# A change to a kernel

A Trainium2 kernel in Tile. Each change is traced through the code before it is run; then its result is given, and at the end why.

## The inputs

From the reference program:

~~~python
D_MODEL = 1024
BATCH = 1
SEQ = 512
DEPTH = 1
DEC_BATCH = 8
DEC_SEQ = 1
PAST_LEN = 2048
PAGE_SIZE = 128
HEAD_DIM = 64
ROPE_DIM = HEAD_DIM // 4
ROPE_THETA = 500000.0
DSWA_GROUPS = ((128, 1), (512, 4), (2048, 16))
HEADS_PER_GROUP = 4
N_GROUPS = len(DSWA_GROUPS)
A_HEADS = N_GROUPS * HEADS_PER_GROUP
A_QKV = A_HEADS * HEAD_DIM
A_OUT = HEADS_PER_GROUP * HEAD_DIM
BAND = 128
M_HEADS = 4
M_INNER = D_MODEL
M_DK = M_INNER // M_HEADS
M_DV = M_INNER // M_HEADS
CONV_W = 4
M_CHUNK = 64
D_FF = -(-(8 * D_MODEL) // (3 * 256)) * 256
PLE_DIM = 256
EPS = 1e-6
NEG = -1e30
OFF_AQ = 0
OFF_AK = OFF_AQ + A_QKV
OFF_AV = OFF_AK + A_QKV
OFF_MQ = OFF_AV + A_QKV
OFF_MK = OFF_MQ + M_INNER
OFF_MV = OFF_MK + M_INNER
OFF_MO = OFF_MV + M_INNER
OFF_MI = OFF_MO + M_INNER
OFF_MF = OFF_MI + M_HEADS
OFF_GA = OFF_MF + M_HEADS
OFF_GB = OFF_GA + D_MODEL
IN_COLS = OFF_GB + D_MODEL
kernel_name = 'dilated_swa_mlstm_hybrid_step'
~~~

The reference program's inputs, by name, type and shape:

~~~text
x_prompt: float32 [1, 512, 1024]
x_sample: float32 [8, 1, 1024]
cache_kv_w128: float32 [1, 8, 128, 2, 4, 64]
cache_kv_w512: float32 [1, 8, 512, 2, 4, 64]
cache_kv_w2048: float32 [1, 8, 2048, 2, 4, 64]
state_conv: float32 [1, 8, 3, 2048]
state_C: float32 [1, 8, 4, 256, 256]
state_n: float32 [1, 8, 4, 256]
state_m: float32 [1, 8, 4]
p_prompt: float32 [1, 1, 512, 256]
p_sample: float32 [1, 8, 1, 256]
norm_mix: float32 [1, 1024]
w_in: float32 [1, 1024, 8456]
conv_w: float32 [1, 4, 2048]
conv_b: float32 [1, 2048]
b_igate: float32 [1, 4]
b_fgate: float32 [1, 4]
mh_norm: float32 [1, 4, 256]
w_proj_a: float32 [1, 256, 1024]
w_proj_b: float32 [1, 1024, 1024]
w_out: float32 [1, 1024, 1024]
norm_ffn: float32 [1, 1024]
w_gate: float32 [1, 1024, 2816]
w_up: float32 [1, 1024, 2816]
w_down: float32 [1, 2816, 1024]
norm_ple: float32 [1, 1024]
w_ple_gate: float32 [1, 1024, 1024]
w_ple_proj: float32 [1, 256, 1024]
norm_final: float32 [1024]
~~~

## The kernel

This version passes the check below. Parts that the changes do not touch are left out, as marked.

~~~python
import bisect
from contextlib import ExitStack
from itertools import cycle
import numpy as np
import concourse.bass as bass
from concourse import mybir
F32 = mybir.dt.float32
F32R = mybir.dt.float32r
AF = mybir.ActivationFunctionType
ALU = mybir.AluOpType
AX = mybir.AxisListType
PSUM = bass.MemoryType.PSUM
DRAM = bass.MemoryType.DRAM
TP, TS = 512, 8
# ... lines 15 to 18 left out
NFF = 22
# ... lines 20 to 29 left out
        sb = ctx.enter_context(tc.tile_pool(name="sb", bufs=1))
# ... lines 31 to 34 left out
PAR = {
    "A": dict(LIM=1.8, SLACK=1.5, THIN=0.8, BIAS=0.3, EVLIM=2.0, PLIM=0.3),
    "B": dict(LIM=0.8, SLACK=0.51, THIN=0.8, BIAS=0.24, EVLIM=1.97, PLIM=0.01),
    "C": dict(LIM=1.59, SLACK=0.52, THIN=0.8, BIAS=0.02, EVLIM=2.16, PLIM=0.5),
    "D": dict(LIM=1.28, SLACK=1.14, THIN=0.8, BIAS=0.32, EVLIM=1.71, PLIM=0.38),
}
class Clock:
    LAT = dict(pe=0.25, act=0.17, dve=0.15, pool=0.15)
    WINDOW = 3.413
    def __init__(self):
        self.t = dict(pe=0.0, act=0.0, dve=0.0, pool=0.0, sp=0.0, hw=0.0, dma=0.0)
        self.slot, self.count, self.wr, self.rd = {}, {}, {}, {}
        self.thin, self.table = 0.0, None
        self.held = []
        self.end, self.busy, self.slow = self.WINDOW, 0.0, 1.0
    def keys(self, ap):
        n = ap.tensor.name
        k = self.slot.get(n, n)
        if k[0] != "pp":
# ... lines 54 to 61 left out
        self.slot[tile.tensor.name] = (tag, i % bufs)
        return tile
    def cost(self, eng, op, out, aps, args):
# ... lines 65 to 86 left out
        per = dict(tensor_tensor=0.00235, tensor_scalar=0.0037,
# ... lines 88 to 106 left out
    def last(self, d, k, eng):
        return max((t for e, t in d.get(k, {}).items() if e != eng), default=0.0)
    def start(self, eng, outs, ins):
        s = self.t[eng]
        for x in ins:
            for k in self.keys(x):
                s = max(s, self.last(self.wr, k, eng))
        for x in outs:
            for k in self.keys(x):
                s = max(s, self.last(self.wr, k, eng), self.last(self.rd, k, eng))
# ... lines 117 to 132 left out
    def emit(self, eng, op, args, kw):
        aps = [x for x in list(args) + list(kw.values()) if hasattr(x, "tensor")]
        outs = [aps[0]]
        if "accum_out" in kw:
            outs.append(kw["accum_out"])
        if op == "tensor_tensor_reduce":
            outs.append(args[-1])
# ... lines 140 to 155 left out
    def ready(self, x):
        return max(self.last(self.wr, k, None) for k in self.keys(x))
    def idle(self, tag, i, bufs):
        k = (tag, i % bufs)
        return max(self.last(self.wr, k, None), self.last(self.rd, k, None))
class Engine:
    def __init__(self, ck, name, e):
        self.ck, self.name, self.e = ck, name, e
    def __getattr__(self, op):
        fn = getattr(self.e, op)
        def call(*args, **kw):
            fn(*args, **kw)
            self.ck.emit(self.name, op, args, kw)
        return call
def _body(nc, a, const, sb, psp, drp):
# ... lines 171 to 179 stand in the diff
        w = WIDTH.get(tag, 520)
        if tag in used:
            used[tag] += 1
        return ck.new(sb.tile(list(shape or (128, w)), dt, name=name, tag=tag, bufs=NB[tag]), tag, NB[tag])
    def small(n, name):
        return tl("sm" if n <= 4 else "sm48", name, (128, n))
    def pair():
        used["pp"] += 1
        return ck.new(psp.tile([128, 2, 512], F32, name="pp", tag="pp", bufs=2), "pp", 2)
    def bank(shape=(128, 512)):
        used["b1"] += 1
        return ck.new(psp.tile(list(shape), F32, name="b1", tag="b1", bufs=4), "b1", 4)
    def f(x):
        return x.bitcast(F32)
    def p2(x):
        return x.rearrange("p (a b) -> p a b", a=2)
    def free(n, tag):
        used[tag] -= n
    P = dict(PAR["A"])
    def on(engs, *tiles, lim=None, **rooms):
        engs = engs.split()
        def ok():
            for tag, n in rooms.items():
                if tag in used and used[tag] + n > NB[tag]:
                    return False
            now = ck.t["pe"]
            for tag, n in rooms.items():
                i = ck.count.get(tag, 0)
                if any(ck.idle(tag, i + j, NB[tag]) > now + P["SLACK"] for j in range(n)):
                    return False
            if engs[0] == "pe":
                t = now
            else:
                t = min(ck.t[e] for e in engs)
                if t > now + (P["LIM"] if lim is None else lim):
                    return False
                t = max(t, now) + 0.1
            return all(ck.ready(x) <= t for x in tiles)
        return ok
    class Cycle:
        def __init__(self, tags):
            self.tags, self.i = tags, 0
        def next(self, n):
            return [self.tags[(self.i + k) % len(self.tags)] for k in range(n)]
# ... lines 224 to 226 left out
    class Procs:
        def __init__(self):
            self.evs, self.live = [], []
        def spawn(self, gen, first=False):
            (self.evs if first else self.live).append([None, gen])
        def run(self):
            for q in (self.evs, self.live):
                for p in list(q):
                    while p[0] is None or p[0]():
                        try:
                            p[0] = next(p[1])
# ... lines 238 to 240 left out
    pr = Procs()
    idle = [0]
    def stall():
        t = ck.t["pe"]
        feed()
        pr.run()
# ... lines 247 to 253 left out
    def store(dst, src, then=None):
# ... lines 255 to 259 left out
        pr.spawn(g())
    def pick(names, op, out, ins):
        def end(n):
            aps = [out] + ins
            s, cost = ck.start(n, [out], ins), ck.cost(n, op, out, aps, ())
            if ck.shares(n, op, aps):
                s, _ = ck.port(s, cost)
            return s + cost + (P["BIAS"] if n == "dve" else 0.0)
        return min(names, key=end)
    ENG = dict(act=S_, dve=V, pool=G_)
# ... lines 270 to 279 left out
        V.scalar_tensor_tensor(dst, x, sc, y, op0=op0, op1=op1)
# ... lines 281 to 292 left out
    def split(hi, lo, src, scale=None):
        if scale is None:
# ... lines 295 to 297 left out
        if pick(("act", "dve"), "tensor_scalar", hi, [src]) == "act":
            S_.activation(hi, src, AF.Copy, scale=scale)
        else:
            V.tensor_scalar(hi, src, scale, None, op0=ALU.mult)
        stt(lo, src, scale, f(hi), ALU.mult, ALU.subtract)
    def hl(src, tag, name, scale=None, w=520):
        hi = tl(tag, name + "h", (128, w), F32R)
        lo = tl(tag, name + "l", (128, w), F32R)
        split(hi, lo, src, scale)
        return hi, lo
    jobs, order = [], []
    order_pos = [0]
    copies = []
    for g, w in enumerate(WINS):
        for b in range(8):
            for r0 in range(0, w - 1, 256):
                copies.append((g, b, r0, min(w - 1, r0 + 256)))
    copies.reverse()
    def cache_copy():
        if copies:
            g, b, r0, r1 = copies.pop()
            SP.dma_start(a[f"kvout{g}"][b, r0:r1], a[f"cache{g}"][b, r0 + 1:r1 + 1])
    def job(chunks, rhs, evac, M=128, group=None, half=None, keep=None):
        j = dict(chunks=chunks, rhs=rhs, evac=evac, M=M, keep=keep, halves=(0, 1) if half is None else (half,), nk=sum(c[2] for c in chunks), i=0)
        jobs.append(j)
        if group is None:
            order.extend((j, c) for c in range(len(chunks)))
        return j
    def group(js):
        n = max(len(j["chunks"]) for j in js)
        for c in range(n):
            order.extend((j, c) for j in js if c < len(j["chunks"]))
    PRODS = {1: ("11", "B11"), 2: ("12", "B21"), 3: ("S4", "B22"), 4: ("22", "T4"), 5: ("S1", "T1"),
             6: ("S2", "T2"), 7: ("S3", "T3")}
    WLAST = {"11": 5, "12": 4, "21": 5, "22": 6}
    def wino(src, rhs, evac, nk=4, early=False):
        j = dict(src=src, rhs=rhs, evac=evac, nk=nk, raw={}, ps={}, tags=wraws[0], p5=not early,
                 seq=(1, 5, 2, 6, 3, 7, 4) if early else (1, 2, 6, 5, 3, 7, 4))
        j["load"] = {0: ("11",), 1: ("21", "22"), 2: ("12",)} if early else {0: ("11",), 1: ("12",), 2: ("21", "22")}
        order.extend((j, c) for c in range(7))
    def product(j, n, engs="dve", *tiles, **kw):
        return lambda: n in j["ps"] and on(engs, j["ps"][n], *tiles, lim=P["EVLIM"], **kw)()
    def pieces(t0, t1, tags, out, lim=None, there=None):
        (b11, b12), (b21, b22) = ([t[:, s] for s in HS] for t in (t0, t1))
        p = {}
        out.append(p)
        def part(x, *names):
            yield on("act dve", x, lim=lim)
            w = [tl(next(tags), "piece", (128, 520), F32R) for _ in names]
            if len(w) == 1:
                w = [w[0][:, s] for s in HS]
            split(*w, x)
            for n, s in zip(names, HS):
                p[n] = tuple(w) if len(names) == 1 else (w[0][:, s], w[1][:, s])
        yield on("dve pool", t0, lim=lim, z=2)
        ta, tb = tl("z", "ta", (128, 520)), tl("z", "tb", (128, 520))
        (s1, s3), (s2, s4) = ([t[:, s] for s in HS] for t in (ta, tb))
        sub(s1, b12, b11)
        yield from part(b11, "B11")
        if there:
            yield from part(s1, "T1")
            yield there
        yield on("dve pool", t1, lim=lim)
        sub(s3, b22, b12)
        yield from part(t1, "B21", "B22")
        yield on("dve pool", ta, lim=lim)
        add(s2, s3, b11)
        yield on("dve pool", tb, lim=lim)
        sub(s4, b21, s2)
        if there:
            yield from part(tb, "T2", "T4")
            yield from part(s3, "T3")
        else:
            yield from part(ta, "T1", "T3")
            yield from part(tb, "T2", "T4")
        free(2, "z")
# ... lines 374 to 378 left out
            V.tensor_tensor(out, x, j["ps"][n], op=ALU.add)
# ... lines 380 to 401 left out
    def onto(j, a, b, half=False):
        a0, a1 = (a[:, s] for s in HS)
        b0 = b[:, HS[0]]
        left = [2]
        def into(x, y):
            yield on("dve pool", x, y)
            add(x, x, y)
            left[0] -= 1
            if not left[0]:
                free(1, "y")
        def sum_up():
            yield product(j, 1, "dve", a)
            if half:
                stt(a0, j["ps"][1], 0.5, a0, ALU.mult, ALU.add)
            else:
                V.tensor_tensor(a0, a0, j["ps"][1], op=ALU.add)
        yield product(j, 1, "act dve", y=1)
        uv = tl("y", "uv")
        u, v = (uv[:, s] for s in HS)
        if half:
            S_.activation(u, j["ps"][1], AF.Copy, scale=0.5)
        else:
            copy(u, j["ps"][1])
        yield from sum_up()
        free(1, "b1")
        yield from plus(j, 2, a0, a0, half)
        yield from plus(j, 6, u, u, half)
        yield from plus(j, 5, v, u, half)
        pr.spawn(into(a1, v))
        pr.spawn(into(b, uv))
        yield from plus(j, 3, a1, a1, half)
        yield from plus2(j, 7, b, half)
        yield from plus(j, 4, b0, b0, half)
        yield lambda: not left[0]
# ... lines 436 to 438 left out
    def dma_chunk():
# ... lines 440 to 449 left out
        src, _, n = j["chunks"][ci]
# ... lines 451 to 454 left out
        raw = tl("raw", "raw", (128, 4, 128))
# ... lines 456 to 498 left out
    def split_chunk():
        c = split_at[0]
        j, ci = order[c]
        if "src" in j:
            split_at[0] += 1
            raw = j["raw"][PRODS[j["seq"][ci]][0]]
# ... lines 505 to 514 left out
        raw = raws.pop(c)[:, :n, :M]
        hi = tl(next(keeptags) if key else "hi", "whi", (128, 4, 128), F32R)
        lo = tl(next(keeptags) if key else "lo", "wlo", (128, 4, 128), F32R)
# ... lines 518 to 521 left out
    def feed(force=False):
        while split_at[0] < min(len(order), order_pos[0] + 3):
# ... lines 524 to 528 left out
            raw = weights_in(c)
# ... lines 530 to 536 left out
    def dense_to(end):
        for c in range(order_pos[0], end):
# ... lines 539 to 549 left out
            src, k0, n = j["chunks"][ci]
# ... lines 551 to 574 left out
        order_pos[0] = end
    def wino_product(j, ci, c):
# ... lines 577 to 582 left out
        ps = bank()[:, :TH]
# ... lines 584 to 587 left out
        hi, lo = parts.pop(c)
        r, nk = j["r"], j["nk"]
# ... lines 590 to 608 left out
    gmix, gffn, gple, gfin = (par[:, 8 * i:8 * i + 8] for i in range(4))
# ... lines 610 to 622 left out
    HS = [slice(h * TH, h * TH + TH) for h in range(2)]
# ... lines 624 to 651 left out
    def gate_rows(gt):
# ... lines 653 to 655 left out
        V.tensor_scalar(gt, gt, gbias, None, op0=ALU.add)
        ig = gt[0:4]
        lf, fz, ab, ez, nz = (rows4(n) for n in ("lf", "fz", "ab", "ez", "nz"))
        bcs, uu, cm, mt, wkr = (rows4(n) for n in ("bcs", "uu", "cm", "mt", "wkr"))
        bcs, uu, cm, wkr = (t[:, :TP] for t in (bcs, uu, cm, wkr))
# ... lines 661 to 664 left out
        S_.activation(ez, ab, AF.Exp, scale=-1.0)
        yield on("dve", ez)
        V.tensor_scalar(ab, ez, 2.0, None, op0=ALU.add)
# ... lines 668 to 671 left out
        V.tensor_tensor(nz, ez, ab, op=ALU.mult)
        yield on("dve")
        V.tensor_tensor(ez, nz, nz, op=ALU.mult)
# ... lines 675 to 680 left out
        V.scalar_tensor_tensor(ab, ab, 1.0, nz, op0=ALU.add, op1=ALU.mult)
        V.tensor_scalar(fz, fz, 0.0, None, op0=ALU.min)
# ... lines 683 to 689 left out
        V.tensor_tensor_scan(cm, uu, uu, 0.0, op0=ALU.max, op1=ALU.max)
# ... lines 691 to 724 left out
    def ev_rope(kind, g, i):
        def gen(ps):
            yield on("dve", rC, rS, ps, lim=P["EVLIM"], z=1)
            z = tl("z", "z")
            sw = tl("sw", "sw")
            V.stream_shuffle(p2(sw), ps, SW)
            V.tensor_tensor(p2(z), ps, p2(rC), op=ALU.mult)
            free(1, "pp")
            yield on("dve pool", sw)
            mul(sw, sw, rS)
            yield on("dve pool", sw, z)
            add(z, z, sw)
            if g == 0:
                yield on("act dve", z, G=2)
                hi, lo = (tl("G", "qk"[kind] + x, (128, TP), F32R) for x in "hl")
                split(hi, lo, z[:, :TP])
                attn[kind, g, i] = hi, lo
            else:
                yield on("act dve", z, G=1)
                t = tl("G", "qk"[kind] + "r", (128, TP))
                copy(t.rearrange("p (r j) -> p r j", r=4), z[:, :TP].rearrange("p (j r) -> p r j", r=4))
                attn[kind, g, i] = t,
            G_.tensor_copy((qs, ks)[kind][:, i, g], z[:, TP:])
            if kind == 1:
                yield on("sp", z)
                SP.dma_start(a["kT"][2 * g + i], z)
            free(1, "z")
        return gen
    def ev_va(g, i):
        def gen(ps):
            yield on("act dve", ps, lim=P["EVLIM"], z=1)
            z = tl("z", "z")
            copy(p2(z), ps)
            free(1, "pp")
            G_.tensor_copy(vs[:, i, g], z[:, TP:])
            yield on("sp", z)
            SP.dma_start(a["vT"][2 * g + i], z)
            yield on("pe", z, cstA, b1=1, G=1)
            v = tl("G", "v", (128, 4, 128))
            bk = bank((128, 4, 128))
            for b in range(4):
                PE.transpose(bk[:, b], z[:, b * 128:(b + 1) * 128] if g == 0 else z[:, b:TP:4], ident)
            free(1, "z")
            yield on("act dve", bk)
            copy(v, bk)
            free(1, "b1")
            attn[2, g, i] = v
# ... lines 772 to 784 left out
    def ev_conv(h, w, dt):
        m = 8 * w + 2 * h + dt
        def gen(ps):
            if w == 0 and dt == 1:
                pr.spawn(load_wkb(h))
            yield on("act dve", ps, lim=P["EVLIM"], zc=1, yc=1)
            zc = tl("zc", "zc")
            y = tl("yc", "yc")
            zs = zc[:, ZO:ZC].rearrange("p (b j) -> p b j", j=4)
            copy(p2(zc[:, 3:523]), ps)
            free(1, "pp")
            G_.memset(zc[:, 0:3], 0.0)
            G_.tensor_copy(zs[:, :, 0:3], cst_s[:, m])
            G_.tensor_copy(zs[:, :, 3], zc[:, TP + 3:TP + 11])
            yield on("act", zc)
            S_.activation(y, zc[:, 0:ZC - 3], AF.Identity, scale=cw[:, m, 0:1], bias=cw[:, m, 4:5])
            for j in range(1, 4):
                yield on("dve", y)
                stt(y, zc[:, j:j + ZC - 3], cw[:, m, j:j + 1], y, ALU.mult, ALU.add)
            yield on("act", y)
            G_.tensor_copy(convo[:, m, 0:3], zc[:, TP:TP + 3])
            G_.tensor_copy(convo[:, m, 3:27].rearrange("p (b j) -> p b j", j=3), zs[:, :, 1:4])
            S_.activation(zc[:, 0:ZC - 3], y, AF.Tanh, scale=0.5)
            yield on("dve", zc)
            stt(y, zc[:, 0:ZC - 3], 1.0, y, ALU.add, ALU.mult)
            free(1, "zc")
            sc = (0.5, 1.0 / 32)[w]
            yield on("act dve", y, G=2)
            ml["qk"[w], h, dt] = hl(y[:, :TP], "G", "m" + "qk"[w], scale=sc, w=512)
            G_.tensor_scalar(qkm[:, h, w, dt], y[:, ZO:ZC - 3:4], sc, None, op0=ALU.mult)
            if w == 0:
                free(1, "yc")
            else:
# ... lines 818 to 823 left out
                yield on("pe", kw, b1=1, WK=2)
                hi = tl("WK", "kwh", (128, 4, 128), F32R)
                lo = tl("WK", "kwl", (128, 4, 128), F32R)
# ... lines 827 to 829 left out
                free(1, "yc")
# ... lines 831 to 834 left out
        return gen
    def ev_vm(h, vt):
        def gen(ps):
            yield on("act dve", ps, lim=P["EVLIM"], z=1)
            z = tl("z", "z")
            copy(p2(z), ps)
            free(1, "pp")
            G_.tensor_copy(vm[:, h, vt], z[:, TP:])
            if vt == 0:
                yield on("pe", z, b1=1, G=4)
                ml["vt", h] = [tuple(tl("G", n, (128, 2, 256), F32R) for n in ("vmh", "vml")) for _ in range(2)]
            else:
                yield lambda: ("vt", h) in ml
                yield on("pe", z, b1=1)
            bk = bank((128, 4, 128))
            for s in range(4):
                PE.transpose(bk[:, s], z[:, s * 128:(s + 1) * 128], ident)
            free(1, "z")
            yield on("act dve", bk)
            for q, (hi, lo) in enumerate(ml["vt", h]):
                c = slice(128 * vt, 128 * vt + 128)
                split(hi[:, :, c], lo[:, :, c], bk[:, 2 * q:2 * q + 2])
            free(1, "b1")
            ml["v", h, vt] = True
        return gen
    def ev_tanh(tag, key, scaled=True):
        room = {tag: 1} if tag in used else {}
        def gen(ps):
            if tag in ("P1", "P2"):
                yield lambda: ("loads", 3) in flag
            if scaled:
                yield on("act", ps, lim=P["EVLIM"], **room)
                t = tl(tag, "th", (128, 520))
                S_.activation(p2(t), ps, AF.Tanh, scale=0.5)
                free(1, "pp")
            else:
                yield lambda: "r0" in flag
                yield on("dve", rb, lim=P["EVLIM"], **room)
                t = tl(tag, "th", (128, 520))
                V.tensor_tensor(p2(t), ps, p2(rb), op=ALU.mult)
                free(1, "pp")
                yield on("act", t)
                S_.activation(t, t, AF.Tanh, scale=0.5)
            ml[key] = t
        return gen
    oas = const.tile([128, 2, 8], F32, name="oas")
    oaf = {}
    def attn_unit(i, lay, blk, P, o_sb, st):
        qs_ = slice(blk * 128, blk * 128 + 128)
        if lay == 0:
            k0 = max(0, blk - 1)
            n = (blk - k0 + 1) * 128
            parts = [(0, slice(k0 * 128, k0 * 128 + n), 0, n)]
            mask = cstA[:, C_M0 + 256 - n:C_M0 + 256]
            vals = [(0, k) for k in range(k0, blk + 1)]
# ... lines 890 to 894 left out
        ops = [t for g, *_ in parts for c in (0, 1) for t in attn[c, g, i]]
        nmx = st[:, 0, :, blk]
        for hh in range(2):
# ... lines 898 to 909 left out
            V.tensor_tensor_reduce(P[:, hh, :n], sc[:, :n], mask, 1.0, -3.0e38, ALU.add, ALU.max,
# ... lines 911 to 913 left out
        for hh in range(2):
            yield on("act", st)
            S_.activation(P[:, hh, :n], P[:, hh, :n], AF.Exp, scale=0.125, bias=nmx[:, hh:hh + 1],
                          accum_out=st[:, 1, hh, blk:blk + 1])
        nb = len(vals)
        yield on("pe", P, b1=1, y=1)
        pt = tl("y", "pt", (128, 2, 2, 128))
        bk = bank((128, 2, 2, 128))
        for hh in range(2):
            for b in range(nb):
                PE.transpose(bk[:, hh, b], P[:, hh, b * 128:(b + 1) * 128], ident)
        free(1, f"P{1 + blk % 2}")
# ... lines 926 to 937 left out
        yield on("act dve", o)
        copy(o_sb[:, blk], o)
        free(1, "b1")
        done[i] = done.get(i, 0) + 1
        if done[i] == 8:
            free(11, "G")
    done = {}
    def one(n, name):
# ... lines 946 to 952 stand in the diff
                tag = f"P{1 + blk % 2}"
                yield on("pe", attn[0, 0, i][0], **{tag: 1})
                P = tl(tag, "P", (128, 2, 256))
                pr.spawn(attn_unit(i, lay, blk, P, o_sb[lay], st[lay]))
        yield lambda: done.get(i, 0) == 8
        yield on("dve", *st, y=1)
        E = tl("y", "E", (128, 512))
        V.tensor_copy(E.rearrange("p (j r) -> p j r", r=4), ident.unsqueeze(2).to_broadcast([128, 128, 4]))
# ... lines 961 to 973 left out
        V.tensor_reduce(nat.rearrange("p q c h -> p (q c h)"), t.rearrange("p (a r) -> p a r", r=4),
                        axis=AX.X, op=ALU.add)
# ... lines 976 to 988 left out
        for lay in range(2):
            V.tensor_tensor(ex[:, lay], ex[:, lay], nm, op=ALU.mult)
# ... lines 991 to 998 left out
        for lay, w in enumerate((ex[:, 0], w1.rearrange("p h r -> p r h"))):
            yield on("dve", w1)
            x = o_sb[lay].rearrange("p b (h d) -> p b h d", h=2)
            V.tensor_tensor(x, x, w.unsqueeze(3).to_broadcast([128, 4, 2, 64]), op=ALU.mult)
        free(1, "b1")
        yield on("pe", *o_sb, b1=2)
        bks = [bank((128, 4, 128)) for lay in range(2)]
        for lay in range(2):
# ... lines 1007 to 1013 stand in the diff
        V.tensor_tensor(ofv, bks[1].rearrange("p r j -> p j r"), ofv, op=ALU.add)
        free(2, "b1")
        oaf[i] = of
    def attn_sample():
        dq = drp.tile([8, 3, 2, 128], F32, name="dq")
        for j in range(2):
            yield on("pe", qs, b1=1, y=1)
            bk = bank((8, 3, 128))
# ... lines 1022 to 1032 left out
        def load(g, bp, kv):
            t = tl("S", "kvb", (128, 2, 256))
# ... lines 1035 to 1037 left out
        def load_q(g, bp):
            t = tl("S", "qb", (128, 2, 256))
# ... lines 1040 to 1042 left out
        yield on("sp", dq, S=4)
        nxt = (load(*seq[0], 0), load_q(*seq[0]))
        for n, (g, bp) in enumerate(seq):
            kb, qb = nxt
            if n + 1 < len(seq):
                yield on("sp", S=2)
# ... lines 1049 to 1052 left out
            V.tensor_reduce(sall[:, g, 2 * bp:2 * bp + 2], kb.rearrange("p b (h d) -> p b h d", h=4),
                            axis=AX.X, op=ALU.add)
            free(2, "S")
        yield on("sp", S=3)
# ... lines 1057 to 1060 left out
        V.tensor_tensor(pqv, qs, ks, op=ALU.mult)
# ... lines 1062 to 1085 left out
        V.tensor_reduce(mx[0:32], scf, axis=AX.X, op=ALU.max)
        V.tensor_scalar(mx[0:32], mx[0:32], -0.125, None, op0=ALU.mult)
        yield on("act", mx)
        S_.activation(scf, scf, AF.Exp, scale=0.125, bias=mx[0:32], accum_out=den[0:32])
# ... lines 1090 to 1112 left out
        V.tensor_tensor(twv, ow, vs, op=ALU.mult)
        free(1, "b1")
        V.tensor_reduce(oas, twv.rearrange("p i g b -> p i b g"), axis=AX.X, op=ALU.add)
        for bp in range(4):
            yield on("pe", *vb, b1=1)
            pv = bank((128, 2, 2, 2))
            for b in range(2):
                for i in range(2):
                    c = (2 * bp + b) * 4 + 2 * i
                    yield on("pe", pT)
                    yield lambda: ck.t["pe"] > ck.thin + P["THIN"]
# ... lines 1124 to 1127 left out
            free(3, "S")
            if bp < 3:
                yield on("sp", S=3)
# ... lines 1131 to 1139 left out
    def mlstm_sample(h):
        yield lambda: all(("k", h, dt) in ml for dt in range(2)) and "rows" in flag
        yield on("pe", qkm, b1=1, S=1)
        bk = bank((8, 2, 2, 128))
        rows = tl("S", "mrows", (8, 2, 256))
# ... lines 1145 to 1153 left out
        free(1, "S")
# ... lines 1155 to 1159 left out
        def load_qk(b):
            qb, kb = tl("P1", "qb", (128, 2, 256)), tl("P2", "kb", (128, 2, 256))
# ... lines 1162 to 1164 left out
        def load_c(b):
            ct = tl("S", "ct", (128, 2, 256))
# ... lines 1167 to 1213 left out
        V.tensor_tensor(nn, nn, tv, op=ALU.add)
# ... lines 1215 to 1228 left out
    def mlstm_prompt(h):
# ... lines 1230 to 1251 left out
        S_.activation(emb, emb, AF.Exp, scale=-1.0)
# ... lines 1253 to 1294 left out
        for vt in range(2):
# ... lines 1296 to 1311 left out
            hm = tl("hm", "hm")
# ... lines 1313 to 1334 left out
        hi, lo = (tl("y", "sqh" + x, (128, 512), F32R) for x in "hl")
# ... lines 1336 to 1339 left out
        PE.matmul(bk, onesr, hi, start=True, stop=False)
        PE.matmul(bk, onesr, lo, start=False, stop=True)
# ... lines 1342 to 1345 left out
        def sample_part():
# ... lines 1347 to 1351 left out
            S_.activation(da[:, TP:], dns[:, 0:8], AF.Square, scale=EPS ** 0.5)
# ... lines 1353 to 1373 left out
        free(2, "hm")
        free(2, "cm")
# ... lines 1376 to 1380 left out
    X0, X = (lambda: xs0), (lambda: xs)
    def j_w(m, evac):
        job(std("w_in", m), X, evac)
# ... lines 1384 to 1389 left out
    def j_mo(h, vt):
        j_w(42 + 2 * h + vt, ev_tanh("OB", ("og", h, vt)))
    group([job([(a["wg"][:, 0:4], 0, 4), (a["wg"][:, 4:8], 4, 4)], X0, ev_gates, M=36, group=1),
           job(std("w_in", 42), X0, ev_tanh("OB", ("og", 0, 0), False), group=1)])
    for m in (1, 2):
        job(std("w_in", 42 + m), X0, ev_tanh("OB", ("og", m // 2, m % 2), False))
    n_pre = len(order)
# ... lines 1397 to 1415 left out
    RING = ("zc", "yc", "P1", "P2")
# ... lines 1417 to 1419 left out
    n_win = len(order)
    SP.dma_start(par, a["par"])
    xr = [tl("G", f"xr{k}") for k in range(KD)]
# ... lines 1423 to 1436 left out
    X0T = ["WK"] * 4 + ["S"] * 5 + ["P1"] * 2 + ["P2"] * 2 + ["cm"] * 2 + ["hm"]
    x0tags = iter(X0T)
    def prep():
        for k in range(KD):
            yield on("act dve", xr[k], par)
            parts = [tl(next(x0tags), "x0", (128, 520), F32R) for _ in range(2)]
            split(*parts, xr[k], gmix[:, k:k + 1])
            xs0.append(parts)
    def renorm(src, gain, tag, out):
        for k in range(KD):
# ... lines 1447 to 1449 left out
            pr.spawn(norm_parts(t, tag, out))
    def norm_parts(t, tag, out):
        yield on("act dve", t)
        out.append(hl(t, tag, "xn"))
        free(1, "y")
    def first_norm():
# ... lines 1456 to 1466 left out
        yield from renorm(xr, gmix, "X", xs)
        free(8, "G")
        yield lambda: order_pos[0] >= n_pre
        for t in X0T:
            free(1, t)
    pr.spawn(prep())
    pr.spawn(first_norm())
# ... lines 1474 to 1480 left out
    for c in "apm":
        if c == "a":
            pr.spawn(chain(attn_prompt(0), attn_prompt(1)))
        elif c == "p":
            pr.spawn(chain(*[mlstm_prompt(h) for h in range(4)]))
        else:
            pr.spawn(ms())
    oa = []
    def mk_oa():
        yield lambda: 1 in oaf and "oas" in flag and "state3" in flag
        for i in range(2):
            yield on("act dve", oaf[i], WK=2)
            hi = tl("WK", "oah", None, F32R)
            lo = tl("WK", "oal", None, F32R)
            split(hi[:, :TP], lo[:, :TP], oaf[i])
            split(hi[:, TP:], lo[:, TP:], oas[:, i])
            oa.append((hi, lo))
    mhh = const.tile([128, 8], F32, name="mhh")
    V.tensor_scalar(mhh, mh, 0.5, None, op0=ALU.mult)
    obp, mixp = [], []
    def mk_ob():
        yield lambda: all((n, 3, t) in ml for n in ("q", "k", "v", "kw") for t in range(2))
        tags = iter(["G"] * 21 + ["S"] * 5 + ["hm"] * 2)
        for h in range(4):
            yield lambda: ("ob", h) in ml
            og = [ml["og", h, vt] for vt in range(2)]
            for vt in range(2):
                yield on("act", og[vt])
                k = 2 * h + vt
# ... lines 1510 to 1516 stand in the diff
            ta = ml["g", 0, m]
            yield on("dve", ta, lim=P["EVLIM"])
            V.scalar_tensor_tensor(p2(ta), p2(ta), 1.0, ps, op0=ALU.add, op1=ALU.mult)
            free(1, "pp")
            flag["ta", m] = True
        return gen
    def ev_pb(q):
        def mixed(t, m):
# ... lines 1525 to 1532 left out
        def gen(j):
            yield product(j, 1, "act dve", y=2)
            uv, c = tl("y", "uv"), tl("y", "c")
            yield from rows(j, c, uv)
            pr.spawn(mix_pieces(c, uv, q), first=True)
            yield from mixed(c, 2 * q)
            yield from rows_more(j, uv)
            yield from mixed(uv, 2 * q + 1)
        return gen
    def mix_pieces(c, uv, q):
        second = lambda: ("mix", 2 * q + 1) in flag
        yield lambda: ("mix", 2 * q) in flag and (q == 3 or second()) and (q == 0 or order_pos[0] >= n_gates[0])
        yield from pieces(c, uv, mixtags, mixp, None, second if q == 3 else None)
# ... lines 1546 to 1550 left out
    wok["cA"] = lambda: "scores" in flag and "oas" in flag and ("ns", 3) in ml and 1 in oaf
    wok["WK"] = lambda: order_pos[0] >= n_pa
    def j_pa(m):
        job([(a["w_pa"][m], 0, 2)], OA, ev_pa(m))
    j_pa(0)
    j_pa(1)
    for q in range(4):
# ... lines 1558 to 1560 left out
        n_pa = len(order)
        wino(pair_src("w_pb", q), lambda: obp, ev_pb(q))
# ... lines 1563 to 1566 left out
        if q == 1:
            n_gates.append(len(order))
    hres, xs2, xs3 = [], [], []
    ssq = {}
    def add_sq(x, name, w=520):
        yield on("act pool", x, y=1)
        sq = tl("y", "sq")[:, :w]
        square(sq, x)
        yield on("dve pool", sq)
        n, acc = ssq.get(name, (0, sq))
        if n:
            add(acc, acc, sq)
            free(1, "y")
        ssq[name] = n + 1, acc
# ... lines 1581 to 1584 left out
    def ev_out(q):
        def gen(j):
            ht = [xres.pop(m) for m in (2 * q, 2 * q + 1)]
            yield from onto(j, *ht, half=True)
            for m, t in zip((2 * q, 2 * q + 1), ht):
                load_xres(m + 4)
                hres.append(t)
                yield on("act dve", t)
                xs2.append(hl(t, "G", "x2", scale=gffn[:, m:m + 1]))
                yield from add_sq(t, "r2")
        return gen
    def load_xres(m):
        if m < 8:
            xres[m] = tl("OB", "h1")
            SP.dma_start(xres[m], xT[:, m])
    wraws[0] = Cycle(["WK"] * 4 + ["rp"] * 2 + ["cA", "cB"])
    for q in range(4):
# ... lines 1602 to 1608 stand in the diff
    NPRE = 3
    def ev_gate(j):
        def gen(ps):
            yield lambda: "r2" in flag
            yield on("dve", rb, lim=P["EVLIM"], y=1)
            sg = tl("y", "sg")
            V.tensor_tensor(p2(sg), ps, p2(rb), op=ALU.mult)
            free(1, "pp")
            yield on("act", sg)
            S_.activation(sg, sg, AF.Silu)
            sgs[j] = sg
        return gen
    def ev_up(j):
        def gen(ps):
            yield lambda: j in sgs
            yield on("dve", sgs[j], ps, lim=P["EVLIM"], hf=1)
            us = hid_tile()
            V.tensor_tensor(p2(us), ps, p2(sgs.pop(j)), op=ALU.mult)
            free(1, "pp")
            free(1, "y")
            yield on("dve pool", us, rb)
            mul(us, us, rb)
            hf.append(us)
        return gen
    def ev_gu(j):
        yield product(j, 1, "act dve", y=2)
        uv, sg = tl("y", "uv"), tl("y", "sg")
        yield from rows(j, sg, uv)
        yield on("act", sg)
        S_.activation(sg, sg, AF.Silu)
        yield from rows_more(j, uv)
        yield on("dve pool", uv, sg, hf=1)
        t = hid_tile()
# ... lines 1642 to 1663 stand in the diff
        if n < NPRE:
            js = [job(std("w_gate", n), X2, ev_gate(n), group=1), job(std("w_up", n), X2, ev_up(n), group=1)]
            if n == 0:
                group(js)
            else:
                for q in js:
                    group([q])
# ... lines 1671 to 1692 stand in the diff
    def load_pe():
        for k in range(2):
            yield on("sp", z=1)
# ... lines 1696 to 1702 stand in the diff
            yield on("act dve", ps)
            t = tl(next(ppttags), "ppt", (128, 520))
            copy(p2(t), ps)
            free(1, "pp")
            ppt[m] = t
        return gen
    sq_last = [], []
    def gained(m, hm):
        yield on("act", hm, lim=0.0)
        S_.activation(hm, hm, AF.Copy, scale=gfin[:, m:m + 1])
    def ev_pg(m, h):
        def gen(ps):
            ps = ps[:, h]
            yield lambda: "r3" in flag
            yield on("dve", rb, lim=P["EVLIM"], z=1)
            gs = tl("z", "gs3")[:, :TH]
            V.tensor_tensor(gs, ps, rb[:, HS[h]], op=ALU.mult)
            free(1, "pp")
            yield on("act", gs)
            S_.activation(gs, gs, AF.Tanh, scale=0.5)
            if m == 7:
                S_.activation(warm, eps_t, AF.Sqrt)
            yield on("dve", gs, ppt[m])
            stt(gs, gs, 1.0, ppt[m][:, HS[h]], ALU.add, ALU.mult)
            hm = hres[m][:, HS[h]]
            yield on("dve", gs)
            stt(hm, gs, 0.5, hm, ALU.mult, ALU.add)
            free(1, "z")
            if m < 6:
                yield from add_sq(hm, ("r4", h), TH)
                pr.spawn(gained(m, hm))
            else:
                yield on("dve", hm, y=1)
                sq = tl("y", "sql")[:, :TH]
                V.tensor_tensor(sq, hm, hm, op=ALU.mult)
                sq_last[h].append(sq)
                yield on("dve", hm)
                V.tensor_scalar(hm, hm, gfin[:, m:m + 1], None, op0=ALU.mult)
        return gen
    def last_norm(h):
# ... lines 1743 to 1754 left out
        S_.activation(rl, bk[:, :TH], AF.Sqrt, scale=1.0 / 1024, bias=eps_t)
        yield on("dve", rl)
        V.reciprocal(rl, rl)
        free(1, "b1")
        for m in range(8):
            yield on("dve pool", rl, hres[m])
            hm = hres[m][:, HS[h]]
            mul(hm, hm, rl)
# ... lines 1763 to 1769 stand in the diff
        for m in range(8):
            job(std("w_pg", m), X3, ev_pg(m, h), half=h, keep=("pg", m))
            if h == 0 and m + 2 < 8:
                job([(a["w_pp"][m + 2], 0, 2)], PEI, ev_pp(m + 2))
    pr.spawn(mk_oa())
    pr.spawn(mk_ob())
    dense_to(n_win)
    P.update(PAR["B"])
    dense_to(n_out - 30)
# ... lines 1779 to 1782 left out
    pr.spawn(xres_ahead())
    dense_to(n_out)
    P.update(PAR["C"])
    SP.dma_start(a["conv"], convo)
    SP.dma_start(a["n"], nout)
    def norm2():
        yield from next_norm("r2")
        tags = iter(["X"] * 16 + ["S"] * 5 + ["hm"] * 2 + ["P1"] * 2 + ["P2"] * 2 + ["cm"])
        for k in range(4):
            yield on("dve", rb, y=2)
            ts = [tl("y", "xn") for _ in range(2)]
            for t, q in zip(ts, (k, k + 4)):
                V.scalar_tensor_tensor(t, hres[q], gffn[:, q:q + 1], rb, op0=ALU.mult, op1=ALU.mult)
# ... lines 1796 to 1805 stand in the diff
    rb2 = tl("y", "rb2")
    for h in range(2):
        pr.spawn(last_norm(h))
    dense_to(len(order))
    while pr.evs or pr.live:
        stall()
    while copies:
        cache_copy()
def _rope():
    c = np.zeros((2, 128, 520), np.float32)
    half = 8
    inv = np.power(500000.0, -np.arange(half, dtype=np.float64) / half).astype(np.float32)
    pos = np.concatenate([np.arange(512), np.full(8, 2048)]).astype(np.float32)
    ang = (pos[:, None] * inv[None, :]).astype(np.float32).astype(np.float64)
    cos, sin = np.cos(ang).T.astype(np.float32), np.sin(ang).T.astype(np.float32)
# ... lines 1821 to 1827 left out
def _consts():
    c = np.zeros((128, 640), np.float32)
    d = np.zeros((128, C_N), np.float32)
    qi, kj = np.arange(128)[:, None], np.arange(128)[None, :]
    neg = np.float32(-1e30)
    c[:, C_M0:C_M0 + 128] = np.where(kj >= qi, 0, neg)
    c[:, C_M0 + 128:C_M0 + 256] = np.where(kj <= qi, 0, neg)
    c[:, C_M12:C_M12 + 128] = np.where(kj <= qi, 0, neg)
    c[:, C_M12 + 128:C_M12 + 256] = np.where((kj <= qi) & ((qi - kj) % 4 == 0), 0, neg)
    d[:, C_R4:C_R4 + 4] = qi % 4 == np.arange(4)
    d[:, C_Z:C_Z + 224] = np.arange(224) == 96 + qi // 4
    c[:, C_ID:C_ID + 128] = np.eye(128)
# ... lines 1840 to 1846 left out
def _tiles(w, nk=4):
    K, N = w.shape
    t = w.reshape(K // (128 * nk), nk, 128, N // 128, 128)
    return np.ascontiguousarray(t.transpose(3, 0, 2, 1, 4))
def _layout(i):
    d = {}
    x = np.concatenate([i["x_prompt"][0], i["x_sample"][:, 0]], 0)
    d["xT"] = np.ascontiguousarray(x.reshape(520, 8, 128).transpose(2, 1, 0))
    p = np.concatenate([i["p_prompt"][0, 0], i["p_sample"][0, :, 0]], 0)
    d["pT"] = np.ascontiguousarray(p.reshape(520, 2, 128).transpose(2, 1, 0))
    par = np.zeros((128, 152), np.float32)
    for n, name in enumerate(("norm_mix", "norm_ffn", "norm_ple", "norm_final")):
        par[:, 8 * n:8 * n + 8] = i[name].reshape(8, 128).T
    cwb = np.concatenate([i["conv_w"][0], i["conv_b"]], 0)
# ... lines 1861 to 1868 left out
    w = i["w_in"][0]
    d["w_in"] = _tiles(np.concatenate([w[:, :6400], w[:, 6408:]], 1))
    wg = np.zeros((128, 8, 36), np.float32)
    g8 = w[:, 6400:6408].reshape(8, 128, 8).transpose(1, 0, 2)
    wg[:, :, 0:4], wg[:, :, 32:36] = g8[:, :, 0:4], g8[:, :, 4:8]
    d["wg"] = wg
    d["w_pa"] = _tiles(i["w_proj_a"][0], 2)[:, 0]
    for n, name in (("w_pb", "w_proj_b"), ("w_out", "w_out")):
# ... lines 1877 to 1884 stand in the diff
        d[f"cache{g}"] = np.ascontiguousarray(i[f"cache_kv_w{wn}"].reshape(8, wn, 512))
    d["sconv"] = np.ascontiguousarray(i["state_conv"][0].reshape(8, 3, 16, 128).transpose(3, 2, 0, 1))
    d["sn"] = np.ascontiguousarray(i["state_n"][0].reshape(8, 4, 2, 128).transpose(3, 1, 2, 0))
    d["sC"] = np.ascontiguousarray(
        i["state_C"][0].reshape(8, 4, 256, 2, 128).transpose(1, 0, 4, 3, 2))
    return d
_OUT = {
    "y": (8, 128, 520), "kT": (6, 128, 520), "vT": (6, 128, 520),
# ... lines 1893 to 1896 left out
def _results(o):
# ... lines 1898 to 1901 left out
    kv = np.stack([k, v], 1)
    for g, w in enumerate(WINS):
        keep = min(w, 512)
        out.append(kv[512 - keep:512, :, g][None, None])
        new = kv[512:, :, g].reshape(8, 1, 2, 4, 64)
        out.append(np.concatenate([o[f"kvout{g}"].reshape(8, w - 1, 2, 4, 64), new], 1)[None])
    cv = o["conv"]
    out.append(cv[:, :, 0:3].transpose(2, 1, 0).reshape(3, 2048)[None, None])
    out.append(cv[:, :, 3:].reshape(128, 16, 8, 3).transpose(2, 3, 1, 0).reshape(8, 3, 2048)[None])
    out.append(o["C_p"].reshape(4, 256, 256)[None, None])
    out.append(o["C_s"].transpose(1, 0, 4, 3, 2).reshape(8, 4, 256, 256)[None])
    n = o["n"].transpose(3, 1, 2, 0).reshape(9, 4, 256)
    out.append(n[0][None, None])
    out.append(n[1:][None])
    out.append(o["m_p"].reshape(1, 1, 4))
    out.append(o["m_s"].T[None])
    return tuple(np.ascontiguousarray(t) for t in out)
# ... lines 1919 to 1926 left out
def kernel(**inputs):
# ... lines 1928 to 1930 left out
    d = _layout({k: np.asarray(v) for k, v in inputs.items()})
# ... lines 1932 to 1935 left out
~~~

## The check

Each version is built for the chip and then run in the instruction-level simulator with its race detector on. The run must end, and the outputs must be finite and agree with the reference within bounds. A version can fail by a data race, a semaphore race, a deadlock, NaN or inf, wrong values, a read of memory that it has not written, or a refusal by the build. The simulator fills memory that was never written with NaN and refuses most reads of bytes that still belong to an earlier tile. Tile gives a tile its slot at its first write; tiles of one tag take their slots in the order in which the code first writes them, while other ready work may be reordered; a deadlock over slots is found when the kernel is built. The race detector takes semaphore waits and drains, with what follows from them, as order. Queue order serves between TensorE's matmuls and transposes, except in the row-tile case below; on another engine it does not order a compute instruction's write after an earlier compute instruction's read, whatever the distance. It also counts as data races, when nothing orders them, two engines on one PSUM bank and 32-partition quadrant, reads included; two matmuls from different row tiles of one tiling mode into one bank and quadrant; and two Pool instructions in which different Q7 cores both read or both write the same 16 partitions, the cores being counted from each operand's start partition. A wait on an engine's compute instruction covers its earlier compute instructions. Most reads of SBUF or PSUM bytes last written under another tensor's name are refused, padding included.

## Change 1, to the kernel above

~~~diff
--- before.py
+++ after.py
@@ -171,9 +171,9 @@
     ck = Clock()
     V, S_, G_, PE, SP = (Engine(ck, n, e) for n, e in (
         ("dve", nc.vector), ("act", nc.scalar), ("pool", nc.gpsimd), ("pe", nc.tensor), ("sp", nc.sync)))
-    NB = dict(raw=3, hi=3, lo=3, S=5, X=16, G=21, WK=4, OB=8, z=3, sw=1, rp=2, cA=1, cB=1, zc=2, yc=2, y=4,
-              P1=2, P2=2, cm=2, on=4, W0=2, W1=2, W2=2, W3=2, hm=2, sm=4, sm48=4,
-              pp=2, b1=4, hf=5)
+    NB = dict(raw=3, hi=3, lo=3, S=5, X=16, G=21, WK=4, OB=8, z=3, sw=1, rp=2, cA=1, cB=1, zc=2, yc=2, y=4, op=2,
+              P1=2, P2=2, cm=2, on=2, W0=2, W1=2, W2=2, W3=2, hm=2, sm=4, sm48=4,
+              pp=2, b1=4, hf=3)
     WIDTH = dict(cA=640, cB=512, W1=384, W2=256, W3=128, raw=512, hi=512, lo=512, zc=ZC, yc=ZC - 3)
     used = dict.fromkeys(("pp", "G", "WK", "b1", "z", "y", "zc", "yc", "S", "P1", "P2", "cm", "hm", "hf"), 0)
     def tl(tag, name, shape=None, dt=F32):
@@ -946,7 +946,7 @@
         return sb.tile([128, n], F32, name=name, tag=name, bufs=1)
     def attn_prompt(i):
         yield lambda: all((k, g, i) in attn for k in range(3) for g in range(3))
-        o_sb = [tl("on", "o_sb", (128, 4, 128)) for lay in range(2)]
+        o_sb = [tl(tag, "o_sb", (128, 4, 128)) for tag in ("on", "op")]
         st = [sb.tile([128, 2, 2, 4], F32, name="st", tag="st", bufs=4) for lay in range(2)]
         for lay in range(2):
             for blk in range(4):
@@ -1007,7 +1007,7 @@
             for b in range(4):
                 PE.transpose(bks[lay][:, b], o_sb[lay][:, b], ident)
         yield on("act dve", bks[0])
-        of = tl("on", "oaf", (128, 512))
+        of = tl(("on", "op")[i], "oaf", (128, 512))
         copy(of, bks[0].rearrange("p b c -> p (b c)"))
         yield on("dve", of, bks[1])
         ofv = of.rearrange("p (j r) -> p j r", r=4)
@@ -1510,7 +1510,7 @@
                 S_.activation(og[vt], og[vt], AF.Copy, scale=mhh[:, k:k + 1])
             yield on("act dve", og[1], **(dict(G=7) if h < 3 else dict(S=5, hm=2)))
             yield from pieces(*og, tags, obp)
-    mixtags = iter(["on"] * 4 + ["sw"] + ["W0"] * 2 + ["cm"] * 2 + ["X"] * 16 + ["G"] * 3)
+    mixtags = iter(["on"] * 2 + ["op"] * 2 + ["sw"] + ["W0"] * 2 + ["cm"] * 2 + ["X"] * 16 + ["G"] * 3)
     def ev_pa(m):
         def gen(ps):
             yield lambda: ("g", 0, m) in ml
@@ -1602,7 +1602,7 @@
         wino(pair_src("w_out", q), lambda: mixp, ev_out(q), early=q == 0)
     n_out = len(order)
     hf, sgs = [], {}
-    hftags = cycle(["on"] * 4 + ["sw"])
+    hftags = cycle(["on"] * 2 + ["sw"])
     def hid_tile():
         used["hf"] += 1
         return tl(next(hftags), "hid", (128, 520))
@@ -1642,22 +1642,25 @@
         mul(t, uv, sg)
         free(2, "y")
         hf.append(t)
-    xp, hp = [], [[], [], []]
-    DTAGS = ["G"] * 21 + ["zc"] * 2 + ["yc"] * 2 + ["W0"] * 2 + ["cm"]
-    def hid_pieces():
-        tags = iter(DTAGS * 2 + ["X"] * 16 + ["S"] * 5)
-        for i in range(NFF // 2):
-            yield lambda: len(hf) > 2 * i + 1 and order_pos[0] >= marks[i // 4]
-            yield from pieces(hf[2 * i], hf[2 * i + 1], tags, hp[i // 4], P["PLIM"])
-            free(2, "hf")
-    def ev_down(q, last):
-        def gen(j):
-            yield from onto(j, hres[2 * q], hres[2 * q + 1])
+    xp, hp = [], []
+    RUNS = ((0, 7), (7, 7), (14, 8))
+    def hid_parts():
+        ring = ["zc", "yc", "W0", "op"] + ["G"] * 10
+        tags = iter(ring + ring[:7] + ["X"])
+        for i in range(NFF):
+            yield lambda: len(hf) > i and order_pos[0] >= (marks["x2"] if 4 <= i < 14 else marks[i - 14] if 14 <= i < 21 else 0)
+            yield on("act dve", hf[i], lim=P["PLIM"])
+            hp.append(hl(hf[i], next(tags), "hp"))
+            free(1, "hf")
+    def ev_down(m, last):
+        def gen(ps):
+            yield on("dve", hres[m], ps, lim=P["EVLIM"])
+            V.tensor_tensor(p2(hres[m]), p2(hres[m]), ps, op=ALU.add)
+            free(1, "pp")
             if last:
-                for m in (2 * q, 2 * q + 1):
-                    yield on("act dve", hres[m])
-                    xs3.append(hl(hres[m], "G", "x3", scale=gple[:, m:m + 1]))
-                    yield from add_sq(hres[m], "r3")
+                yield on("act dve", hres[m])
+                xs3.append(hl(hres[m], "X" if m == 0 else "G", "x3", scale=gple[:, m:m + 1]))
+                yield from add_sq(hres[m], "r3")
         return gen
     X2, X3 = (lambda: xs2), (lambda: xs3)
     def j_gu(n):
@@ -1671,22 +1674,30 @@
             return
         wino({f"{r + 1}{k + 1}": a[w][n, k] for r, w in enumerate(("w_gate", "w_up")) for k in range(2)},
              lambda: xp, ev_gu)
-    def j_down(p):
-        nk = 4 if p < 2 else 3
-        for q in range(4):
-            wino({f"{r + 1}{k + 1}": a["w_down"][2 * q + r, :, 8 * p + nk * k:8 * p + nk * k + nk]
-                  for r in range(2) for k in range(2)}, lambda: hp[p], ev_down(q, p == 2), nk)
-    marks = []
+    def j_down(p, m):
+        k0, n = RUNS[p]
+        job([(a["w_down"][m, :, k:min(k + 4, k0 + n)], k - k0, min(4, k0 + n - k)) for k in range(k0, k0 + n, 4)],
+            lambda: Run(k0), ev_down(m, p == 2))
+    class Run:
+        def __init__(self, k0):
+            self.k0 = k0
+        def __len__(self):
+            return len(hp) - self.k0
+        def __getitem__(self, k):
+            return hp[self.k0 + k]
+    marks = {}
+    downs = [(p, m) for p in range(2) for m in range(8)]
     for n in range(NFF):
-        if n == 10:
-            j_down(0)
-            marks.append(len(order))
         j_gu(n)
         if n == NPRE - 1:
-            marks.append(len(order))
-    marks.append(len(order))
-    j_down(1)
-    j_down(2)
+            marks["x2"] = len(order)
+        if n >= 8:
+            for p, m in [downs.pop(0) for _ in range(2 if n in (9, 15) else 1) if downs]:
+                j_down(p, m)
+                if m == 7:
+                    marks.update({RUNS[p][0] + i: len(order) for i in range(RUNS[p][1])})
+    for p, m in downs + [(2, m) for m in range(8)]:
+        j_down(p, m)
     n_down = len(order)
     pe = []
     ppt = {}
@@ -1696,7 +1707,7 @@
             t = tl("z", "pt")
             SP.dma_start(t, a["pT"][:, k])
             yield on("act dve", t)
-            pe.append(hl(t, "on", "pe"))
+            pe.append(hl(t, ("on", "cm")[k], "pe"))
             free(1, "z")
     def ev_pp(m):
         def gen(ps):
@@ -1763,7 +1774,7 @@
             store(a["y"][m][:, HS[h]], hres[m][:, HS[h]])
     PEI = lambda: pe
     ppttags = iter(["hm"] * 2 + ["P1"] * 2 + ["P2"] * 2 + ["W0"] * 2)
-    keeptags = iter(["zc"] * 2 + ["yc"] * 2 + ["cm"] * 2 + ["G"] * 5 + ["S"] * 5 + ["X"] * 16)
+    keeptags = iter(["S"] * 5 + ["X"] * 12 + ["cA", "cB"] + ["zc"] * 2 + ["yc"] * 2 + ["G"] * 7 + ["rp"] * 2)
     for m in range(2):
         job([(a["w_pp"][m], 0, 2)], PEI, ev_pp(m))
     for h in range(2):
@@ -1796,10 +1807,10 @@
             yield from pieces(*ts, tags, xp)
             free(2, "y")
     pr.spawn(norm2())
-    pr.spawn(hid_pieces())
-    dense_to(marks[2])
+    pr.spawn(hid_parts())
+    dense_to(n_down - 16)
     P.update(PAR["D"])
-    dense_to(n_down - 12)
+    dense_to(n_down - 6)
     pr.spawn(load_pe())
     dense_to(n_down)
     pr.spawn(next_norm("r3"))
@@ -1877,8 +1888,8 @@
         d[n] = _tiles(i[name][0].reshape(4, 2, 128, 1024).transpose(1, 0, 2, 3).reshape(1024, 1024))
     d["w_gate"] = _tiles(i["w_gate"][0])
     d["w_up"] = _tiles(i["w_up"][0])
-    wd = _tiles(i["w_down"][0], 22)[:, 0]
-    d["w_down"] = np.ascontiguousarray(wd[:, :, [0, 2, 4, 6, 1, 3, 5, 7, 8, 10, 12, 14, 9, 11, 13, 15, 16, 18, 20, 17, 19, 21]])
+    wd = np.ascontiguousarray(_tiles(i["w_down"][0], 22)[:, 0])
+    d["w_down"] = wd
     d["w_pg"] = _tiles(i["w_ple_gate"][0])
     d["w_pp"] = _tiles(i["w_ple_proj"][0], 2)[:, 0]
     for g, wn in enumerate(WINS):
~~~

### Trace

1. Hunks in order.
   - NB: `on` 4→2, new `op=2`, virtual `hf` 5→3.
   - `o_sb` uses one `on` and one `op`; `oaf` uses `("on","op")[i]`.
   - `mixtags`: `on`*2 + `op`*2 at the head.
   - `hftags`: `on`*2 + `sw`.
   - `hid_pieces` becomes `hid_parts` (one hi/lo pair per hidden tile). `ev_down` now evacuates a `pp` pair per m. `xs3[0]` moves to tag `X`.
   - `j_down` becomes a dense `job` over `Run(k0)`; `marks` is a dict; the downs are interleaved from n=8.
   - `load_pe`: tags `on` and `cm`.
   - `keeptags` are reordered, with `cA`, `cB` and `rp` added.
   - Tail: `hid_parts` is spawned and the `dense_to` points move.
   - Host: the `w_down` permutation is dropped.

2. Space. `on`+`op` hold 4 slots of 520 fp32 columns, as `on` did. `hf` is only in `used` and names no tile. There is no growth. Every tag named already has a bufs entry, `op` included, and `WIDTH.get(tag, 520)` serves it. PSUM stays at 2 pairs (4 banks) plus 4 single banks, 8 in all.

3. `on`/`op` in attention. Do the smaller rings block? `chain(attn_prompt(0), attn_prompt(1))` is sequential. `on` first writes: o_sb lay0 (i=0), oaf[0], o_sb lay0 (i=1). The third needs the first, whose transposes come before `of` is written. `op`: o_sb lay1 (i=0), o_sb lay1 (i=1), oaf[1]; the third needs the first, already read. Neither ring is asked for a slot whose reads are still to be issued.

4. `mixtags`. One `pieces` call takes B11 1, B21/B22 2, T1/T3 2, T2/T4 2 = 7 tiles; the `there` branch takes 1+1+2+2+1 = 7. Four calls take 28; the list has 2+2+1+2+2+16+3 = 28. Its two `on` tiles replace oaf[0] and o_sb (i=1), its `op` tiles o_sb (i=1) and oaf[1]. The mix needs `ta`, which needs `w_pa` products over `oa`, whose split in `mk_oa` reads both `oaf`. Closed.

5. Hidden tiles. Tile i+3 follows tile i on the cycle on,on,sw. `used["hf"]` caps at 3, and `free(1, "hf")` comes after `hl(hf[i], ...)`, in index order. So tile 3 (`on`) is written after the split of tile 0, tile 5 (`sw`) after that of tile 2, and tile 21 (`on`) after that of tile 18. The first ones replace mix pieces, all read before `n_out`.

6. Tags of `hp`. `ring` = zc, yc, W0, op, G×10 (14), plus `ring[:7]`, plus X: 14+7+1 = 22 = NFF. Each entry takes two slots.
   - i=0..3: zc, yc, W0, op have two bufs each. The W0 and op mix tiles are past use after `n_out`. `wraws[0]` does not cycle over zc/yc from `w_out` on.
   - i=4..13: 20 G slots of 21. xs2 holds 16 G until the three dense gate/up blocks. The gate `marks["x2"]` is the order length after n=2, so their reads are issued.
   - i=14..20: gate `marks[i - 14]`, keys 0..6, all set after `j_down(0, 7)`. i=14 replaces hp[0] in zc, i=17 hp[3] in op, i=18,19,20 replace hp[4],[5],[6] in G. All belong to run 0, fully read by then.
   - i=21: X, while xp holds 16 X. hf[21] is appended after `rows_more` of block 21. The body of `rows_more` is left out, but that second row is the end of the last wino job that reads xp.

7. Can the gates deadlock with only 3 hidden tiles? Downs placed: n=8 one, n=9 two, n=10..14 one each = 8, so `(0,7)` stands after block 14. Tiles 14, 15 and 16 may wait unsplit with room 3, and order passes block 14 before needing them. At n=8, run 0 needs hp[0..6], from blocks 0..6. n=15 places (1,0) and (1,1), n=16..21 six more = 16, so `downs` ends empty. Run 1 needs hp[7..13], whose G slots need only the x2 mark. Run 2 follows all blocks. `marks[0]` is read when i=14, a dict filled at trace start before any spawn. No cycle.

8. `Run.__len__` returns `len(hp) - k0`; can it be negative, which Python refuses? Run 1 is first consulted after run 0 has used hp[6], so len(hp) ≥ 7. Run 2 comes after hp[13] was used, so ≥ 14. The consuming lines of `dense_to` are left out; an integer index works with `__getitem__`, and a slice would not. No printed line takes a slice.

9. Weight indexing. `_tiles(w, 22)` is (8,1,128,22,128), and `[:, 0]` gives (8,128,22,128). `a["w_down"][m, :, k:...]` is (128,n,128), fitting raw (128,4,128). Run 0: chunks k=0 (4), k=4 (3), with rhs offsets 0 and 4. Run 1: k=7 (4), k=11 (3). Run 2: k=14 (4), k=18 (4). These cover 22 blocks once, in natural order, so dropping the permutation matches. Does hf follow block order? Dense blocks 0..2 append through `ev_up`, wino blocks through `ev_gu` only after seven later products, so the order holds.

10. `ev_down`. `ps` is a `pp` pair view as in `ev_va`, and `p2(hres[m])` has two halves of 260. One PSUM input and one SBUF input are legal on VectorE; the Trainium skill's PSUM page allows one PSUM tensor input. `free(1,"pp")` follows the add. Are hres reads for xp and xs2 earlier? xp is needed by block 3, the first down comes after block 8. Could `xs3.append` go out of order between m and m+1? Each down(2,m) has 8 k-tiles, several µs of matmul, and m+2 needs m's pair back. m stands earlier in the process list with an earlier ready time. `ssq` is updated with no yield between its read and write; `y` holds one accumulator plus transients that each finish alone.

11. G and X late. During run 2, G holds hp[18..20] (6) and xs3[1..7] (14) = 20 of 21. X holds hp[21] 2 and xs3[0] 2. Keep tiles: 8 m × 2 chunks × 2 = 32; list 5+12+2+2+2+7+2 = 32. X: 12+4 = 16 of 16. G: 14+7 = 21 of 21, hp[18..20] having ended with run 2. zc/yc follow hp[14],[15]. cA, cB and rp follow wino raws, read before block 21's products; a 512-column tile fits cB. All are held for half 1 with nothing later on those tags.

12. `load_pe` starts at `n_down - 6`. Run 2 has 16 chunks, so ten have run, hp[21] exists, and every hidden tile is split: `on` is free for pe[0]. `cm` takes pe[1] hi/lo; its xp tile died with block 21. `ppttags` W0 tiles are written in the pg phase, after hp[16].

13. Weighing. Slot counts close at exactly full rings (X 16, G 21). The riskiest new access is hp[18..20] written into G slots of hp[4..6], closed by `marks.update({RUNS[p][0] + i: len(order) ...})` after down (0,7). What remains is the unseen index form in `dense_to`. The forecast is a pass.

Verdict before the run: it passes the check (chance of passing: 83 in 100).

### Result

The version passed the check. It also gave the right result on a Trainium2 chip.

## Why change 1 passed

A near version deadlocked:

~~~text
DeadlockException: Deadlock detected!
Tile raw_9267 (needed by I-9268, InstDMACopy from kernel.py::167) is waiting for a slot of tag 'WK' of pool 'sb' (bufs=4); all of that tag's slots are held by raw_8880, raw_8882, raw_8884, raw_8886.
Tile hph_9019 (needed by I-9021, InstTensorCopy from kernel.py::167) is waiting for a slot of tag 'zc' of pool 'sb' (bufs=2); all of that tag's slots are held by hph_8851, hpl_8852.
If the tiles on a line above must be live at the same time, raise bufs= for their tag or give some of them another tag.
  line 1944, in kernel: _build(nc, d, _tile.TileContext)
  line 1936, in _build: with tile_context(nc) as tc:
~~~

From that version to this one:

~~~diff
--- before.py
+++ after.py
@@ -1646,6 +1646,6 @@
     RUNS = ((0, 7), (7, 7), (14, 8))
     def hid_parts():
-        ring = (["zc"] * 2 + ["yc"] * 2 + ["W0"] * 2 + ["op"] * 2 + ["G"] * 20) * 2
-        tags = iter(ring[:42] + ["X"] * 2)
+        ring = ["zc", "yc", "W0", "op"] + ["G"] * 10
+        tags = iter(ring + ring[:7] + ["X"])
         for i in range(NFF):
             yield lambda: len(hf) > i and order_pos[0] >= (marks["x2"] if 4 <= i < 14 else marks[i - 14] if 14 <= i < 21 else 0)
@@ -1660,5 +1660,5 @@
             if last:
                 yield on("act dve", hres[m])
-                xs3.append(hl(hres[m], "G", "x3", scale=gple[:, m:m + 1]))
+                xs3.append(hl(hres[m], "X" if m == 0 else "G", "x3", scale=gple[:, m:m + 1]))
                 yield from add_sq(hres[m], "r3")
         return gen
@@ -1708,5 +1708,5 @@
             SP.dma_start(t, a["pT"][:, k])
             yield on("act dve", t)
-            pe.append(hl(t, ("on", "op")[k], "pe"))
+            pe.append(hl(t, ("on", "cm")[k], "pe"))
             free(1, "z")
     def ev_pp(m):
@@ -1775,5 +1775,5 @@
     PEI = lambda: pe
     ppttags = iter(["hm"] * 2 + ["P1"] * 2 + ["P2"] * 2 + ["W0"] * 2)
-    keeptags = iter(["S"] * 5 + ["X"] * 14 + ["cm"] * 2 + ["zc"] * 2 + ["yc"] * 2 + ["G"] * 5 + ["rp"] * 2)
+    keeptags = iter(["S"] * 5 + ["X"] * 12 + ["cA", "cB"] + ["zc"] * 2 + ["yc"] * 2 + ["G"] * 7 + ["rp"] * 2)
     for m in range(2):
         job([(a["w_pp"][m], 0, 2)], PEI, ev_pp(m))
@@ -1889,6 +1889,6 @@
     d["w_gate"] = _tiles(i["w_gate"][0])
     d["w_up"] = _tiles(i["w_up"][0])
-    wd = _tiles(i["w_down"][0], 22)[:, 0]
-    d["w_down"] = np.ascontiguousarray(wd[:, :, [0, 2, 4, 6, 1, 3, 5, 7, 8, 10, 12, 14, 9, 11, 13, 15, 16, 18, 20, 17, 19, 21]])
+    wd = np.ascontiguousarray(_tiles(i["w_down"][0], 22)[:, 0])
+    d["w_down"] = wd
     d["w_pg"] = _tiles(i["w_ple_gate"][0])
     d["w_pp"] = _tiles(i["w_ple_proj"][0], 2)[:, 0]
~~~

`hid_parts` calls `hl(hf[i], next(tags), "hp")`, and `hl` writes both hi and lo on the one tag it is given. In this kernel one list entry therefore spends two slots, and `zc`, `yc`, `W0` and `op` have two each. The risky place is hp[0..6], which must all be live until `(0, 7)` has read them. The line that keeps this right is `ring = ["zc", "yc", "W0", "op"] + ["G"] * 10`: each two-slot tag appears once, and ten G entries take 20 of 21 slots. Reuse by `ring[:7]` waits for `marks[i - 14]`, set after run 0's last down.

The near version listed slots instead of pairs: `["zc"] * 2 + ["yc"] * 2 + ...`. Its second entry sent hp[1] to `zc` as well. The message shows this: `hph_9019` waits for `zc`, whose two slots are held by `hph_8851` and `hpl_8852`. These are hp[0], since only hp[0] and hp[1] of that list fall on `zc`. Those are released only after run 0, and run 0 needs hp[1], so the cycle is closed. The raw load waiting on `WK` is likely the weight stream backed up in the same stall.

The deciding rule comes from the code and the message: a tag's slots must hold everything live on it at once.

The trace in hindsight. The forecast was right. Step 6 decided it, with "Each entry takes two slots" and the count 14+7+1 = 22; step 7 closed the gate side with 8 downs placed by block 14. Two statements are inexact, and neither changes the verdict. Step 7 says that `marks` is filled "before any spawn", but `pr.spawn(prep())` and others stand earlier; what holds is that it is filled before `pr.spawn(hid_parts())`. Steps 6 and 13 let hp[18..20] take all the G slots of hp[4..6], but hp[4..13] fill only 20 of the 21, so one of the six new tiles can take the slot left over. Recounted: 28 mix tiles, 20 G slots for hp[4..13], 32 keep tiles, G at 14+7 = 21, X at 12+4 = 16. Step 8 rested on the unseen index form in `dense_to`, step 6 on the unseen body of `rows_more`, and step 10 on a guess that evacuations keep their order. The pass settles the first, and the right result on the chip agrees with all three.

To carry over. When tiles are moved to a tag list whose entries each feed a helper that writes a hi and a lo on one tag, count two slots per entry and check that the tiles live together up to their last consumer fit each tag's `bufs`.
